# A change to a kernel

A Trainium2 kernel in raw Bass. Each change is traced through the code before it is run; then its result is given, and at the end why.

## The inputs

From the reference program:

~~~python
D_MODEL = 1024
BATCH = 1
SEQ = 256
DEPTH = 2
EPS = 1e-5
HEAD_DIM = 64
SSD_HEADS = 8
SSD_WIDTH = SSD_HEADS * HEAD_DIM
SSD_GROUPS = 2
SSD_STATE = 128
SSD_CHUNK = 128
CONV_K = 4
XBC_WIDTH = SSD_WIDTH + 2 * SSD_GROUPS * SSD_STATE
MOBA_HEADS = 4
MOBA_WIDTH = MOBA_HEADS * HEAD_DIM
MOBA_BLOCK = 256
MOBA_TOPK = 3
MOBA_QBLOCK = 64
SWA_HEADS = 4
SWA_KV_HEADS = 2
SWA_WIDTH = SWA_HEADS * HEAD_DIM
SWA_KV_WIDTH = SWA_KV_HEADS * HEAD_DIM
SWA_WINDOW = 128
SWA_BLOCK = 128
MIX_WIDTH = SSD_WIDTH + MOBA_WIDTH + SWA_WIDTH
N_IN = SSD_WIDTH + XBC_WIDTH + SSD_HEADS + 3 * MOBA_WIDTH + SWA_WIDTH + 2 * SWA_KV_WIDTH
PEER_HEADS = 8
PEER_TOPK = 16
PEER_NKEYS = 128
PEER_EXPERTS = PEER_NKEYS * PEER_NKEYS
PEER_DKEY = 256
PEER_HALF = PEER_DKEY // 2
PEER_CHUNK = 128
NSA_HEADS = 8
NSA_HEAD_DIM = 64
NSA_KV_HEADS = 2
NSA_GROUP = NSA_HEADS // NSA_KV_HEADS
NSA_WIDTH = NSA_HEADS * NSA_HEAD_DIM
KV_WIDTH = NSA_KV_HEADS * NSA_HEAD_DIM
CMP_LEN = 32
CMP_STRIDE = 16
def setup_inputs(seed=0):
    out = dict(first_inputs(seed))
    for name, value in second_inputs(seed + 1).items():
        if name != "x":
            out[name + "_2"] = value
    return out
def setup_inputs(seed=0):
    import zlib
    import numpy as np
    out = dict(_drawn_inputs(seed))
    spreads = {}
    factors = {'norm2_g': 2.884,
     'conv_b': 4.935,
     'ssd_norm_g': 3.953,
     'moba_norm_g': 4.514,
     'swa_sinks': 3.444,
     'swa_norm_g': 4.372,
     'ffn1_pre_g_2': 2.911,
     'ffn1_post_g_2': 3.714,
     'nsa_out_g_2': 3.427,
     'ret_gn_g_2': 6.096,
     'mix_post_g_2': 3.098,
     'xa_pre_g_2': 3.483,
     'xa_post_g_2': 3.343,
     'ffn2_pre_g_2': 5.3,
     'ffn2_post_g_2': 7.359}
    for name, (base, spread) in spreads.items():
        noise = np.random.default_rng([zlib.crc32(name.encode()), seed]).standard_normal(out[name].shape)
        drawn = base * np.exp(spread * noise) if base else spread * noise
        out[name] = __import__('jax').numpy.asarray(drawn.astype(out[name].dtype))
    for name, factor in factors.items():
        out[name] = (out[name] * factor).astype(out[name].dtype)
    return out
~~~

## The kernel

This version passes the check below. Parts that the changes do not touch are left out, as marked.

~~~python
from contextlib import ExitStack
import concourse.bass as bass
import numpy as np
from concourse import mybir
F32 = mybir.dt.float32
F32R = mybir.dt.float32r
U32 = mybir.dt.uint32
ALU = mybir.AluOpType
ACT = mybir.ActivationFunctionType
AX = mybir.AxisListType
P = 128
DEPTH = 2
D = 1024
T = 256
TT = T // P
KC = D // P
# ... lines 17 to 22 left out
LOWEST = -3.0e38
# ... lines 24 to 39 left out
C_ID, C_STRICT, C_KEEP, C_CAUS, C_BAND, C_IOTA, C_END = np.cumsum([0, 128, 128, 384, 256, 384, 128]).tolist()
# ... lines 41 to 44 left out
K2 = dict(zip(["f1", "mix", "xa", "mem", "f2", "pe", "w2", "end"], np.cumsum([0, 8, 8, 8, 8, 8, 32, 256]).tolist()))
# ... lines 46 to 56 left out
    def fill(self, name, n, bank=None, times=1):
# ... lines 58 to 95 left out
    for hf in range(2):
# ... lines 97 to 146 left out
class At:
# ... lines 148 to 151 left out
    def bank(self, name, i=0):
        return self.ps[:, self.plan.fills[name, i][0], :]
# ... lines 154 to 156 left out
    def free(self, name, i=0, it=0):
        b, n = self._use(name, i, it)
        return self.be[b], n + 1
    def filled(self, name, i=0, it=0):
        b, n = self._use(name, i, it)
        return self.bf[b], n + 1
# ... lines 163 to 165 left out
    def fill_sem(self, name, i=0):
        return self.bf[self.plan.fills[name, i][0]]
# ... lines 168 to 180 left out
    def used_sem(self, name, i):
        return self.tu[self.plan.tiles[name, i] % RING]
# ... lines 183 to 186 left out
class Parted:
# ... lines 188 to 196 left out
    def split_free(self, r):
        return self._used[r % 2], 2 * self.turn + (r // 2 + 1)
    def used_sem(self, r):
        return self._used[r % 2]
# ... lines 201 to 208 left out
def two_mixers_and_peer_then_nsa_retention_memory(nc, a, out):
    first = plan_first()
    mid = Plan([DEPTH * c for c in first.count], 0)
# ... lines 212 to 215 left out
    with ctx:
        def sb(name, n, dt=F32):
            return ctx.enter_context(nc.sbuf_tensor(name, [P, n], dt))
        def sem(name):
            return ctx.enter_context(nc.semaphore(name))
# ... lines 221 to 227 left out
        mod = sb("mod", 6 * D)
# ... lines 229 to 232 left out
        hT = ctx.enter_context(nc.sbuf_tensor("hT", [P, KC, T], F32))
        cst = sb("cst", C_END)
        rowp = sb("rowp", R1["end"])
        colp = sb("colp", K2["end"])
# ... lines 237 to 247 left out
        def S(name):
            if name not in signals:
                signals[name] = sem(name)
            return signals[name]
        def at(plan, l):
            return At(plan, l, banks_filled, banks_emptied, tiles_landed, tiles_used, ps, ring)
# ... lines 254 to 257 left out
        def part(plan, l, name, i, after=0):
            n = plan.parts[name, i] + after
            return parted(l * plan.turns + (plan.turn_base + n // 4)), n % 4
        ident = cst[:, C_ID:C_ID + P]
# ... lines 262 to 313 left out
        hT_up = parts_at("hT_upper", [P, KC, T], hT_at)
# ... lines 315 to 321 left out
        hT2 = hT_up, parts_at("hT2_lower", [P, KC, T], work_at + 4 * 12288)
# ... lines 323 to 335 left out
        gr = view(work, 6144, 1024, "p (a n) -> p a n", a=TT)
# ... lines 337 to 358 left out
        SS, RR, RS = st[:, 0:8], st[:, 8:16], st[:, 16:24]
# ... lines 360 to 370 left out
        def _(sp):
# ... lines 372 to 374 left out
            def experts_over(e, slot):
# ... lines 376 to 378 left out
                elif slot < RING:
                    sp.wait_ge(*e.split_free(0))
                    sp.wait_ge(*e.split_free(1))
                sp.sem_inc(S("held"), 1)
# ... lines 383 to 388 left out
            with sp.Fori(0, DEPTH) as l:
# ... lines 390 to 396 left out
                sp.sem_inc(S("held"), 1)
# ... lines 398 to 412 left out
        def _(g):
            for b in range(8):
                g.sem_inc(banks_emptied[b], 1)
            for s in range(RING):
                g.sem_inc(tiles_used[s], 1)
            g.sem_inc(S("first_done"), 1)
            g.sem_inc(S("second_done"), 1)
            for r in range(4):
                g.sem_inc(raw_parted[r], 1)
            for s in range(2):
                g.sem_inc(parts_used[s], 1)
# ... lines 424 to 427 left out
            with g.Fori(0, DEPTH) as l:
# ... lines 429 to 431 left out
                for hf in range(2):
                    with g.Fori(0, GROUPS // 2) as it:
                        for b in range(2):
                            g.wait_ge(S("marked"), l * 64 + it * 2 + (32 * hf + b + 1))
# ... lines 436 to 440 left out
                    with g.Fori(0, TURNS) as it:
                        e = experts(l, hf, it)
                        lower_turn(e)
            with g.Fori(0, DEPTH * second.turns) as it:
                lower_turn(parted(it + second.turn_base))
# ... lines 446 to 459 stand in the diff
                e_, r = part(k.plan, l, name, i)
                pe.wait_ge(*e_.parted(r))
                pe.wait_ge(*k.free(name, i))
# ... lines 463 to 468 left out
                m.then_inc(k.fill_sem(name, i), 1)
                pe.drain().then_inc(e_.used_sem(r), 1)
            def parts_by_token(k, l, name, tile, fill, tiles=2, chunks=KC, cols=NBLK, src=hT2):
                for t in range(TT):
                    pe.wait_ge(*k.free(name, fill + t))
                for i in range(tiles):
# ... lines 475 to 477 left out
                    for t in range(TT):
# ... lines 479 to 484 left out
                        if i == tiles - 1:
                            m.then_inc(k.fill_sem(name, fill + t), 1)
                    if i == tiles - 1:
                        pe.drain().then_inc(e_.used_sem(r), 1)
                    else:
                        m.then_inc(e_.used_sem(r), 1)
            def scores(k, name, i, q, kt):
                pe.wait_ge(*k.free(name, i))
                b = k.bank(name, i)
                mm(b[:, 0:P], q[:, 0:P], kt[:, 0:P], start=True, stop=True, skip_group_check=True)
                mm(b[:, P:3 * P], q[:, P:T], kt, start=True, stop=True, skip_group_check=True)\
                    .then_inc(k.fill_sem(name, i), 1)
            def turn(k, name, i, src):
                pe.wait_ge(*k.free(name, i))
                for j in range(3):
                    m = nc.tensor.transpose(k.bank(name, i)[:, j * P:(j + 1) * P], src[:, j * P:(j + 1) * P], ident)
                m.then_inc(k.fill_sem(name, i), 1)
# ... lines 502 to 507 left out
            with pe.Fori(0, DEPTH) as l:
                k = at(first, l)
                for i in range(12):
                    pe.wait_ge(*k.landed("ada", i))
                    pe.wait_ge(*k.free("ada", i))
# ... lines 513 to 516 left out
                    if i == 0:
                        pe.wait_ge(S("mod_bias"), l * 16 + 16)
                        pe.sem_inc(S("held"), 1)
                    mm(k.bank("ada", i), ones[0:1, :], ada_bias[:, i * NBLK:(i + 1) * NBLK], start=False, stop=False)
                    pe.wait_ge(S("ada_acc"), l * 12 + (i + 1))
# ... lines 522 to 529 stand in the diff
                for i in range(2, 10):
                    parts_by_feature(k, l, "win", i, src=hT1)
# ... lines 532 to 543 left out
                for t in range(TT):
                    pe.wait_ge(*k.free("xs", t))
# ... lines 546 to 548 left out
                    m.then_inc(k.fill_sem("xs", t), 1)
                for g_ in range(2):
                    pe.wait_ge(*k.free("cb", g_))
# ... lines 552 to 554 left out
                    mm(b[:, T:3 * P], conv[:, 4 + g_, P:T], conv[:, 6 + g_, P:T], start=True, stop=True,
                       skip_group_check=True).then_inc(k.fill_sem("cb", g_), 1)
# ... lines 557 to 559 left out
                pe.wait_ge(*k.free("mO"))
# ... lines 561 to 567 left out
                m.then_inc(k.fill_sem("mO"), 1)
# ... lines 569 to 571 left out
                pe.wait_ge(*k.free("sO"))
# ... lines 573 to 578 left out
                m.then_inc(k.fill_sem("sO"), 1)
                def seg(i):
                    name, j = ("seg01", i) if i < 2 else ("seg", i - 2)
                    pe.wait_ge(S("seg_in"), l * SSD_H + (i + 1))
                    pe.wait_ge(*k.free(name, j))
# ... lines 584 to 586 left out
                    mm(b[:, T:3 * P], Aseg[:, i % 2, P:2 * P], tri, start=True, stop=True, skip_group_check=True)\
                        .then_inc(k.fill_sem(name, j), 1)
# ... lines 589 to 595 left out
                pe.wait_ge(*k.free("y", 0))
                pe.wait_ge(*k.free("y", 1))
                for i in range(SSD_H):
                    ssd_y(i)
                    if i + 2 < SSD_H:
# ... lines 601 to 614 stand in the diff
                    parts_by_feature(k, l, "wq", i, src=hT1)
                for i in range(8):
                    pe.wait_ge(*k.emptied("wq", i))
                for i in range(8):
                    t, hp = i // 4, i % 4
                    pe.wait_ge(*k.free("s", i))
                    for j in range(4):
                        c = 4 * hp + j
                        key = colp[:, K1["k1" if j % 2 == 0 else "k2"]:][:, 0:P]
                        m = mm(k.bank("s", i)[:, j * P:(j + 1) * P], qT[:, c, t * P:(t + 1) * P], key,
                               start=True, stop=True, skip_group_check=True)
                    m.then_inc(k.fill_sem("s", i), 1)
                pe.wait_ge(S("chosen"), l + 1)
                for i in range(2):
                    pe.wait_ge(*k.free("eT", i))
# ... lines 630 to 632 left out
                    m.then_inc(k.fill_sem("eT", i), 1)
                for hf in range(2):
                    with pe.Fori(0, GROUPS // 2) as it:
                        for b in range(2):
                            pe.wait_ge(S("hotA"), l * 64 + it * 2 + (32 * hf + b + 1))
                            pe.wait_ge(S("hotB"), l * 64 + it * 2 + (32 * hf + b + 1))
                            for j in range(2):
                                pe.wait_ge(*k.free(f"G{hf}", 2 * b + j, it))
# ... lines 641 to 645 left out
                                m.then_inc(k.fill_sem(f"G{hf}", 2 * b + j), 1)
                    if hf == 0:
                        for i in range(4):
                            pe.wait_ge(*k.free("acc", i))
                            mm(k.bank("acc", i), zeros, cst[:, 0:NBLK], start=True, stop=False,
                               skip_group_check=True)
                    with pe.Fori(0, TURNS) as it:
                        x_ = experts(l, hf, it)
                        for u in range(2):
                            pe.wait_ge(*x_.parted(u))
                            pe.wait_ge(*k.free(f"U{hf}", u, it))
                            for e in range(2):
                                for p_, (w, src) in enumerate(three_passes(hT1)):
                                    w = w[:, u, :].rearrange("p (c n) -> p c n", c=KC)
                                    for c in range(KC):
                                        m = mm(k.bank(f"U{hf}", u)[:, e * T:(e + 1) * T],
                                               w[:, c, e * P:(e + 1) * P], src[:, c, :],
# ... lines 663 to 669 stand in the diff
                            for w, src in three_passes((hid_up, hid_lo)):
                                w = w[:, u, :].rearrange("p (c n) -> p c n", c=2)
                                for c in range(2):
                                    for t in range(TT):
                                        for dh in range(2):
# ... lines 675 to 691 stand in the diff
                        parts_by_feature(k, l, f + "gu", i)
                    for i in range(FC - 8, FC):
                        pe.wait_ge(*k.emptied(f + "gu", i))
# ... lines 695 to 702 stand in the diff
                    parts_by_feature(k, l, "nin", i)
                parts_by_token(k, l, "nin", 10, 10)
# ... lines 705 to 707 left out
                pe.wait_ge(*k.free("hid"))
                for i in range(4):
# ... lines 710 to 718 left out
                    if i == 3:
                        m.then_inc(k.fill_sem("hid"), 1)
                        pe.drain().then_inc(e_.used_sem(r), 1)
                    else:
                        m.then_inc(e_.used_sem(r), 1)
                pe.wait_ge(*k.free("hidT"))
                pe.wait_ge(*k.emptied("hid"))
                pe.sem_inc(S("held"), 1)
# ... lines 727 to 729 left out
                m.then_inc(k.fill_sem("hidT"), 1)
                pe.wait_ge(*k.free("kc"))
# ... lines 732 to 742 left out
                m.then_inc(k.fill_sem("kc"), 1)
                pe.wait_ge(*k.free("cS"))
# ... lines 745 to 755 left out
                m.then_inc(k.fill_sem("cS"), 1)
# ... lines 757 to 762 left out
                def all_values(name, exp_signal, c0):
# ... lines 764 to 766 left out
                    pe.wait_ge(*k.free(name + "O", 0))
                    pe.wait_ge(*k.free(name + "O", 1))
# ... lines 769 to 774 left out
                    pe.drain().then_inc(k.fill_sem(name + "O", 0), 1)
                    pe.drain().then_inc(k.fill_sem(name + "O", 1), 1)
                all_scores("wS", 2)
                pe.wait_ge(S("cprob"), l + 1)
                pe.wait_ge(*k.free("cPT"))
                for j in range(4):
                    m = nc.tensor.transpose(k.bank("cPT")[:, j * P:(j + 1) * P], cPad[:, j * P:(j + 1) * P], ident)
                m.then_inc(k.fill_sem("cPT"), 1)
                pe.wait_ge(*k.emptied("cPT"))
                for t in range(TT):
                    pe.wait_ge(*k.free("cO", t))
# ... lines 786 to 789 left out
                    m.then_inc(k.fill_sem("cO", t), 1)
                all_values("w", "wexp", 2 * HD)
                all_scores("lS", 0)
                for i in range(RH):
                    pe.wait_ge(*k.free("rS", i))
                    b = k.bank("rS", i)
                    mm(b[:, 0:T], kr[:, i, 0:P], qr[:, i, :], start=True, stop=True, skip_group_check=True)
                    mm(b[:, T:3 * P], kr[:, i, P:T], qr[:, i, P:T], start=True, stop=True, skip_group_check=True)\
                        .then_inc(k.fill_sem("rS", i), 1)
                all_values("l", "lexp", 0)
                pe.wait_ge(*k.free("rO", 0))
                pe.wait_ge(*k.free("rO", 1))
                for i in range(RH):
                    pe.wait_ge(*k.emptied("rS", i))
                    c = slice(i * P, (i + 1) * P)
# ... lines 805 to 818 stand in the diff
                for i in (0, 2):
                    parts_by_token(k, l, "xv", i, i, src=memT2)
                for i in range(4):
                    pe.wait_ge(*k.emptied("xT", i))
# ... lines 823 to 827 left out
                for i in range(XH):
                    pe.wait_ge(*k.emptied("xq", i))
                    pe.wait_ge(*k.free("xS", i))
# ... lines 831 to 834 left out
                    m.then_inc(k.fill_sem("xS", i), 1)
                for i in range(XH):
                    pe.wait_ge(S("xprob"), l * XH + (i + 1))
                    pe.wait_ge(*k.free("xPT", i))
# ... lines 839 to 841 left out
                    m.then_inc(k.fill_sem("xPT", i), 1)
                for i in range(XH):
                    pe.wait_ge(*k.emptied("xPT", i))
                    pe.wait_ge(*k.free("xO", i))
# ... lines 846 to 851 left out
                    m.then_inc(k.fill_sem("xO", i), 1)
# ... lines 853 to 858 left out
        def _(act):
            f = nc.scalar.activation
            def root(tag, value):
                act.wait_ge(S(tag + "_inv_var"), value)
                f(RS, RR, ACT.Sqrt).then_inc(S(tag + "_rstd"), 1)
            def take(k, name, i, dst, func=ACT.Copy, src=None, **kw):
                act.wait_ge(*k.filled(name, i))
                f(dst, k.bank(name, i) if src is None else src, func, **kw).then_inc(k.empty_sem(name, i), 1)
            def softmax_exp(buf, heads, neg, total, ready, value, done):
                act.wait_ge(S(ready), value)
                for i in range(heads):
                    for t in range(TT):
                        s = buf[:, i, 0:P] if t == 0 else buf[:, i, P:3 * P]
# ... lines 872 to 880 stand in the diff
                    if plan.parts[name, i] + 2 < len(plan.parts):
                        upper_part(*part(plan, l, name, i, after=2))
            def upper_tokens(k, name, signal):
                for i in range(4):
                    act.wait_ge(*k.filled(name, i))
                    f(hT_up[:, 2 * i:2 * i + 2, :].rearrange("p c t -> p (c t)"), k.bank(name, i), ACT.Copy)\
                        .then_inc(S(signal), 1)
# ... lines 888 to 892 left out
            with act.Fori(0, DEPTH) as l:
# ... lines 894 to 925 left out
                f(stat(72, 16), stat(56, 16), ACT.Exp, scale=-1.0).then_inc(S("sp_exp"), 1)
# ... lines 927 to 952 left out
                for hf in range(2):
                    if hf == 1:
                        act.wait_ge(S("gated"), l * 64 + 32)
                    with act.Fori(0, GROUPS // 2) as it:
                        for b in range(4):
                            act.wait_ge(*k.filled(f"G{hf}", b, it))
                            f(G[:, bass.ds(it * 16 + 4 * b, 4), :],
                              k.bank(f"G{hf}", b).rearrange("p (t a i) -> p t a i", t=4, a=2)[:, :, 0, :],
                              ACT.Copy).then_inc(S("gates_up"), 1)
# ... lines 962 to 968 stand in the diff
                                f(gact[:, u, :, :], k.bank(f"U{hf}", u), ACT.Gelu).then_inc(k.empty_sem(f"U{hf}", u), 1)
            act.wait_ge(S("first_done"), DEPTH + 1)
            act.dma_start(h[:, :, :], a["mem"][0].rearrange("(a p) n -> p a n", a=TT)).then_inc(S("mem_in"), 16)
            act.dma_start(mod[:, 0:D], a["final_g"].rearrange("(o n) -> o n", o=1).broadcast_to([P, D]))\
# ... lines 973 to 976 left out
            act.dma_start(mod[:, R2["end"]:R2["end"] + 484], a["const2"][:, C2["cbias"]:C2["ret"]])\
                .then_inc(S("const2_in"), 16)
            root("mid", 1)
            root("mid", 2)
            k = at(mid, 0)
            for i in (1, 3):
                take(k, "mT", i, memnT[:, 2 * i:2 * i + 2, :])
            with act.Fori(0, DEPTH) as l:
# ... lines 985 to 990 stand in the diff
                act.wait_ge(S("mid_done"), 1)
                act.dma_start(mod[:, 0:R2["end"]], a["row2"][bass.ds(l, 1), :].broadcast_to([P, R2["end"]]))\
# ... lines 993 to 1000 stand in the diff
                        if i >= 4:
# ... lines 1002 to 1008 left out
                        take(k, name + "d", i, h[:, i % 2, (i // 2) * NBLK:(i // 2 + 1) * NBLK])
# ... lines 1010 to 1015 stand in the diff
                ahead("nin", 2, 2)
# ... lines 1017 to 1022 left out
                for t in range(TT):
                    take(k, "nin", 12 + t, gr[:, t, :], ACT.Silu)
                ahead("nin", 14, 2)
                for t in range(TT):
                    act.wait_ge(*k.filled("nin", 14 + t))
# ... lines 1028 to 1031 left out
                act.wait_ge(*k.filled("hid"))
# ... lines 1033 to 1039 left out
                for i in range(NSA_H):
                    if i == 0:
                        act.wait_ge(*k.filled("wO", 1))
# ... lines 1043 to 1045 left out
                upper_tokens(k, "oT", "upper2")
                for i in range(4):
                    if i % 2 == 0:
                        ahead("nout", i, 2)
# ... lines 1050 to 1055 stand in the diff
                for i in range(4):
                    if i % 2 == 0:
                        ahead("xv", i, 2)
                    take(k, "xv", i, vx[:, i % 2, (i // 2) * NBLK:(i // 2 + 1) * NBLK])
                for i in range(4):
                    ahead("xq", i)
                    take(k, "xq", i, qx[:, 2 * i:2 * i + 2, :], scale=(2 * P) ** -0.5)
# ... lines 1063 to 1079 left out
        def _(v):
# ... lines 1081 to 1084 left out
            def rstd(tag, value, eps):
# ... lines 1086 to 1089 left out
                v.wait_ge(S(tag + "_rstd"), value)
            def take(k, name, i, dst, src=None, scale=1.0):
                v.wait_ge(*k.filled(name, i))
                v.tensor_scalar(dst, k.bank(name, i) if src is None else src, scale, None, ALU.mult)\
                    .then_inc(k.empty_sem(name, i), 1)
            def masked_max(k, name, i, bias, buf, heads, top):
                v.wait_ge(*k.filled(name, i))
                v.sem_inc(S("held"), 1)
                for t in range(TT):
                    c = slice(0, P) if t == 0 else slice(P, 3 * P)
                    j = top + t * heads + i
                    m = v.tensor_tensor_reduce(out=buf[:, i, c], in0=k.bank(name, i)[:, c], in1=bias[:, c],
                                               scale=1.0, scalar=LOWEST, op0=ALU.add, op1=ALU.max,
# ... lines 1103 to 1111 left out
            def lower_tokens(k, name, lower_, signal, before):
                for i in range(4):
                    v.wait_ge(S(signal), before + (i + 1))
# ... lines 1115 to 1122 left out
            with v.Fori(0, DEPTH) as l:
# ... lines 1124 to 1126 left out
                def normed(g0, value):
                    mean_squares([(x[:, t, :], h[:, t, :]) for t in range(TT)], [D] * TT)
                    rstd("one", value, EPS1)
                    for t in range(TT):
                        v.scalar_tensor_tensor(out=h[:, t, :], in0=x[:, t, :], scalar=RS[:, t:t + 1],
                                               in1=rowp[:, g0:g0 + D], op0=ALU.mult, op1=ALU.mult)
                    v.drain()
                def modulated(shift, signal):
                    for t in range(TT):
                        v.scalar_tensor_tensor(out=h[:, t, :], in0=mod[:, shift + D:shift + 2 * D], scalar=1.0,
# ... lines 1137 to 1144 stand in the diff
                        v.wait_ge(S("x_in"), 16)
                        v.sem_inc(S("held"), 1)
# ... lines 1147 to 1149 left out
                    acc = mod[:, i * NBLK:(i + 1) * NBLK]
# ... lines 1151 to 1197 left out
                v.tensor_scalar(y, u, 1.0, None, ALU.add).then_inc(S("sp_one"), 1)
# ... lines 1199 to 1228 left out
                for t in range(TT):
                    v.wait_ge(*k.filled("xs", t))
# ... lines 1231 to 1237 left out
                for g_ in range(2):
                    v.wait_ge(*k.filled("cb", g_))
                    v.tensor_tensor(cbm[:, g_, :], k.bank("cb", g_)[:, 0:384], keep, ALU.mult)\
                        .then_inc(k.empty_sem("cb", g_), 1)
                def seg_in(i):
                    if i >= 2:
                        v.wait_ge(*k.filled("seg01" if i < 4 else "seg", i - 2 if i < 4 else i - 4))
# ... lines 1245 to 1258 left out
                for name, c0, rc in (("mO", 512, 232), ("sO", 768, 240)):
                    v.wait_ge(*k.filled(name))
# ... lines 1261 to 1273 left out
                for t in range(TT):
                    v.wait_ge(*k.filled("y", t))
# ... lines 1276 to 1285 left out
                for j, (t, c0, n, _) in enumerate(parts[2:]):
                    v.tensor_tensor_reduce(out=tmpA[:, j // 2, (j % 2) * 256:(j % 2 + 1) * 256],
                                           in0=h[:, t, c0:c0 + n], in1=h[:, t, c0:c0 + n], scale=1.0 / n, scalar=0.0,
                                           op0=ALU.mult, op1=ALU.add, accum_out=SS[:, 2 + j:3 + j])
                rstd("one", l * 3 + 2, EPS1)
# ... lines 1291 to 1297 stand in the diff
                        if name == "wout" and i % 2 == 0:
                            ahead("wout", i, 2)
# ... lines 1300 to 1302 left out
                        v.wait_ge(*k.filled(name, i))
                        v.tensor_tensor(tmpA[:, i % 2, :], k.bank(name, i), mod[:, gate0:][:, c], ALU.mult)\
# ... lines 1305 to 1319 left out
                v.sem_inc(S("held"), 1)
# ... lines 1321 to 1373 left out
                for hf in range(2):
                    if hf == 1:
                        for r in range(2):
                            v.wait_ge(*experts(l, 1, 0).split_free(r))
                        v.sem_inc(S("held"), 1)
                    def spread(it, b):
                        v.wait_ge(*k.filled(f"G{hf}", 2 * b + 1, it - 1))
# ... lines 1381 to 1385 left out
                    def collect(it, b):
                        for j in range(2):
                            v.wait_ge(S("gates_up"), l * 128 + it * 4 + (64 * hf + 2 * b + j + 1))
                            both = k.bank(f"G{hf}", 2 * b + j).rearrange("p (t a i) -> p t a i", t=4, a=2)
                            g_ = G[:, bass.ds(it * 16 + (8 * b + 4 * j), 4), :]
                            v.tensor_tensor(g_, g_, both[:, :, 1, :], ALU.add)\
                                .then_inc(k.empty_sem(f"G{hf}", 2 * b + j), 1)
# ... lines 1393 to 1401 left out
                    with v.Fori(0, TURNS) as it:
                        e = experts(l, hf, it)
                        for r in range(4):
                            v.wait_ge(*e.upper(r))
                            lower_part(v, r, slice(0, PART // 2))
                            if r >= 2:
                                u = r - 2
                                v.wait_ge(*k.emptied(f"U{hf}", u, it))
# ... lines 1410 to 1420 left out
            mean_squares([(x[:, t, :], scr[:, 2048 + t * D:2048 + (t + 1) * D]) for t in range(TT)], [D] * TT)
            rstd("mid", 1, EPS1)
            for t in range(TT):
                v.scalar_tensor_tensor(out=x[:, t, :], in0=x[:, t, :], scalar=RS[:, t:t + 1], in1=mod[:, 0:D],
                                       op0=ALU.mult, op1=ALU.mult)
            v.drain()
# ... lines 1427 to 1434 stand in the diff
            for i in (1, 3):
                v.wait_ge(*k.emptied("mT", i))
# ... lines 1437 to 1440 left out
            with v.Fori(0, DEPTH) as l:
                k = at(second, l)
# ... lines 1443 to 1445 left out
                    lower_of(*part(second, l, "f1gu", n))
                def pre_norm(value, n):
# ... lines 1448 to 1463 stand in the diff
                                                       scalar=colp[:, g0 + c:g0 + c + 1],
                                                       in1=hT2[0][:, c, :].bitcast(F32), op0=ALU.mult,
                                                       op1=ALU.subtract)
                        m.then_inc(k.empty_sem(name, i), 1)
                def post_norm(name, value, g0, factor):
                    for i in range(4):
                        v.wait_ge(*k.emptied(name, i))
                    mean_squares([(h[:, t, :], scr[:, 2048 + t * D:2048 + (t + 1) * D]) for t in range(TT)], [D] * TT)
                    rstd("two", value, EPS2)
                    for t in range(TT):
                        v.scalar_tensor_tensor(out=h[:, t, :], in0=h[:, t, :], scalar=RS[:, t:t + 1],
                                               in1=mod[:, g0:g0 + D], op0=ALU.mult, op1=ALU.mult)
                    v.drain()
                    for t in range(TT):
                        v.scalar_tensor_tensor(out=x[:, t, :], in0=h[:, t, :], scalar=factor, in1=x[:, t, :],
                                               op0=ALU.mult, op1=ALU.add)
# ... lines 1480 to 1486 stand in the diff
                        v.wait_ge(*k.filled(name + "gu", i + 1))
                        gate_, up_ = sgate[:, i // 2 % 2, :], k.bank(name + "gu", i + 1)
# ... lines 1489 to 1495 left out
                    post_norm(name + "d", l * 10 + (r + 1), R2[name], 0.5)
# ... lines 1497 to 1503 stand in the diff
                    ahead("nin", i)
                    v.wait_ge(*k.filled("nin", i))
# ... lines 1506 to 1529 left out
                v.wait_ge(*k.filled("hidT"))
# ... lines 1531 to 1537 left out
                v.wait_ge(*k.filled("kc"))
# ... lines 1539 to 1547 left out
                v.wait_ge(*k.filled("cS"))
                v.tensor_tensor(cS, k.bank("cS")[:, 0:240], cb3, ALU.add).then_inc(k.empty_sem("cS"), 1)
# ... lines 1550 to 1564 left out
                def maxima(name, top, signal):
# ... lines 1566 to 1568 left out
                    v.tensor_scalar(stat(top + 16, 16), stat(top, 16), -1.0, None, ALU.mult).then_inc(S(signal), 1)
# ... lines 1570 to 1575 left out
                def combine(name, br):
                    for t in range(TT):
                        v.wait_ge(*k.filled(name, t))
# ... lines 1579 to 1590 left out
                v.wait_ge(*k.filled("cO", 1))
# ... lines 1592 to 1597 left out
                v.wait_ge(*k.filled("wPT", NSA_H - 1))
                combine("wO", 2)
                maxima("lS", 72, "lmax")
                for i in range(RH):
                    v.wait_ge(*k.filled("rS", i))
# ... lines 1603 to 1615 left out
                for t in range(TT):
                    v.wait_ge(*k.filled("rO", t))
                    v.tensor_copy(h[:, t, 512:D], k.bank("rO", t)).then_inc(k.empty_sem("rO", t), 1)
# ... lines 1619 to 1637 left out
                for t in range(TT):
                    v.tensor_tensor(ro[t], ro[t], column(RS[:, 4 * t:4 * t + 4], P), ALU.mult)
                v.drain()
                for t in range(TT):
                    v.tensor_tensor(h[:, t, 512:D], h[:, t, 512:D], mod[:, R2["ret"]:R2["ret"] + 512], ALU.mult)
# ... lines 1643 to 1650 stand in the diff
                pre_norm(l * 10 + 7, 2)
                for c in range(KC):
                    v.tensor_scalar(memT2[0][:, c, :], memnT[:, c, :], colp[:, K2["mem"] + c:K2["mem"] + c + 1], None,
                                    ALU.mult)
                v.drain()
                for c in range(KC):
                    m = v.scalar_tensor_tensor(out=memT2[1][:, c, :], in0=memnT[:, c, :],
# ... lines 1658 to 1664 stand in the diff
                    v.wait_ge(*k.filled("xS", i))
                    v.tensor_reduce(stat(264 + 2 * i, 2), k.bank("xS", i).rearrange("p (t n) -> p t n", t=TT), AX.X,
# ... lines 1667 to 1735 left out
def kernel(**inputs):
# ... lines 1737 to 1741 left out
    for l in range(DEPTH):
# ... lines 1743 to 1761 left out
        q, kc, vc, ks, vs, kw, vw, ga, qr, kr, vr, gr = np.split(w, np.cumsum([512] + [128] * 6 + [24] + [512] * 3), 1)
# ... lines 1763 to 1789 left out
~~~

## The check

Each version is built for the chip and then run in the instruction-level simulator with its race detector on. The run must end, and the outputs must be finite and agree with the reference within bounds. A version can fail by a data race, a semaphore race, a deadlock, NaN or inf, wrong values, a read of memory that it has not written, or a refusal by the build. The simulator fills memory that was never written with NaN and refuses most reads of bytes that still belong to an earlier tile. The race detector takes semaphore waits and drains, with what follows from them, as order. Queue order serves between TensorE's matmuls and transposes, except in the row-tile case below; on another engine it does not order a compute instruction's write after an earlier compute instruction's read, whatever the distance. It also counts as data races, when nothing orders them, two engines on one PSUM bank and 32-partition quadrant, reads included; two matmuls from different row tiles of one tiling mode into one bank and quadrant; and two Pool instructions in which different Q7 cores both read or both write the same 16 partitions, the cores being counted from each operand's start partition. A wait on an engine's compute instruction covers its earlier compute instructions. Most reads of SBUF or PSUM bytes last written under another tensor's name are refused, padding included.

## Change 1, to the kernel above

~~~diff
--- before.py
+++ after.py
@@ -446,14 +446,19 @@
         @block.tensor
         def _(pe):
             mm = nc.tensor.matmul
-            def transposes(k, name, src):
-                for i in range(4):
-                    pe.wait_ge(*k.free(name, i))
-                    for j in range(4):
-                        c, t = 2 * i + j // 2, j % 2
-                        m = nc.tensor.transpose(k.bank(name, i)[:, j * P:(j + 1) * P],
-                                                src[:, t, c * P:(c + 1) * P], ident)
-                    m.then_inc(k.fill_sem(name, i), 1)
+            def transposes(k, name, src, signal, value):
+                for t in range(TT):
+                    pe.wait_ge(S(signal), value + (t + 1))
+                    pe.sem_inc(S("held"), 1)
+                    for i in range(4):
+                        if t == 0:
+                            pe.wait_ge(*k.free(name, i))
+                        for e in range(2):
+                            c = 2 * i + e
+                            m = nc.tensor.transpose(k.bank(name, i)[:, (2 * e + t) * P:(2 * e + t + 1) * P],
+                                                    src[:, t, c * P:(c + 1) * P], ident)
+                        if t == TT - 1:
+                            m.then_inc(k.fill_sem(name, i), 1)
             def three_passes(src):
                 return (lower, src[0]), (upper, src[1]), (upper, src[0])
             def parts_by_feature(k, l, name, i, src=hT2):
@@ -522,8 +527,7 @@
                     mm(k.bank("ada", i), ones, mod[:, i * NBLK:(i + 1) * NBLK], start=False, stop=True)\
                         .then_inc(k.fill_sem("ada", i), 1)
                     pe.drain().then_inc(k.used_sem("ada", i), 1)
-                pe.wait_ge(S("h1"), l + 1)
-                transposes(k, "hT", h)
+                transposes(k, "hT", h, "h1", l * TT)
                 for i in range(4):
                     pe.wait_ge(*k.emptied("hT", i))
                 parts_by_token(k, l, "win", 0, 0, src=hT1)
@@ -601,14 +605,12 @@
                         seg(i + 2)
                 pe.drain().then_inc(k.fill_sem("y", 0), 1)
                 pe.drain().then_inc(k.fill_sem("y", 1), 1)
-                pe.wait_ge(S("ycat"), l + 1)
-                transposes(k, "yT", h)
+                transposes(k, "yT", h, "ycat", l * TT)
                 for i in range(4):
                     pe.wait_ge(*k.emptied("yT", i))
                 parts_by_token(k, l, "wout", 0, 0, src=hT1)
                 parts_by_token(k, l, "wout", 2, 2, src=hT1)
-                pe.wait_ge(S("h2"), l + 1)
-                transposes(k, "h2T", h)
+                transposes(k, "h2T", h, "h2", l * TT)
                 for i in range(4):
                     pe.wait_ge(*k.emptied("h2T", i))
                 for i in range(8):
@@ -663,7 +665,6 @@
                                                start=(p_ == 0 and c == 0), stop=(p_ == 2 and c == KC - 1),
                                                skip_group_check=True)
                             m.then_inc(k.fill_sem(f"U{hf}", u), 1)
-                            pe.drain().then_inc(x_.used_sem(u), 1)
                         for u in range(2):
                             pe.wait_ge(*x_.parted(2 + u))
                             pe.wait_ge(S("gated"), l * 64 + it * 2 + (32 * hf + u + 1))
@@ -675,17 +676,15 @@
                                             m = mm(k.bank("acc", 2 * t + dh), src[:, u, c, t * P:(t + 1) * P],
                                                    w[:, c, dh * NBLK:(dh + 1) * NBLK], start=False, stop=False,
                                                    skip_group_check=True)
-                            m.then_inc(x_.used_sem(2 + u), 1)
+                            m.then_inc(x_.used_sem(2 + u), 2)
                 for i in range(4):
                     mm(k.bank("acc", i)[:, 0:2], zeros, cst[:, 0:2], start=False, stop=True,
                        skip_group_check=True).then_inc(k.fill_sem("acc", i), 1)
-            pe.wait_ge(S("memn"), 1)
-            transposes(at(mid, 0), "mT", h)
+            transposes(at(mid, 0), "mT", h, "memn", 0)
             with pe.Fori(0, DEPTH) as l:
                 k = at(second, l)
                 def ffn(f, n):
-                    pe.wait_ge(S("pre2"), l * 4 + (n + 1))
-                    transposes(k, f + "T", h)
+                    transposes(k, f + "T", h, "pre2", (l * 4 + n) * TT)
                     for i in range(4):
                         pe.wait_ge(*k.emptied(f + "T", i))
                     for i in range(FC):
@@ -695,8 +694,7 @@
                     for nb in range(2):
                         parts_by_token(k, l, f + "d", 6 * nb, 2 * nb, tiles=6, chunks=FC, src=hid2)
                 ffn("f1", 0)
-                pe.wait_ge(S("pre2"), l * 4 + 2)
-                transposes(k, "nT", h)
+                transposes(k, "nT", h, "pre2", (l * 4 + 1) * TT)
                 for i in range(4):
                     pe.wait_ge(*k.emptied("nT", i))
                 for i in range(10):
@@ -805,14 +803,12 @@
                     three_blocks(k.bank("rO", 0)[:, c], k.bank("rO", 1)[:, c], rS[:, i, :], vr[:, 0, c], vr[:, 1, c])
                 pe.drain().then_inc(k.fill_sem("rO", 0), 1)
                 pe.drain().then_inc(k.fill_sem("rO", 1), 1)
-                pe.wait_ge(S("ocat"), l + 1)
-                transposes(k, "oT", h)
+                transposes(k, "oT", h, "ocat", l * TT)
                 for i in range(4):
                     pe.wait_ge(*k.emptied("oT", i))
                 parts_by_token(k, l, "nout", 0, 0)
                 parts_by_token(k, l, "nout", 2, 2)
-                pe.wait_ge(S("pre2"), l * 4 + 3)
-                transposes(k, "xT", h)
+                transposes(k, "xT", h, "pre2", (l * 4 + 2) * TT)
                 pe.wait_ge(S("memT"), l + 1)
                 for i in range(4):
                     parts_by_feature(k, l, "xk", i, src=memT2)
@@ -872,9 +868,9 @@
                         j = t * heads + i
                         m = f(s, s, ACT.Exp, bias=st[:, neg + j:neg + j + 1], accum_out=st[:, total + j:total + j + 1])
                 m.then_inc(S(done), 1)
-            def upper_part(e, r):
+            def upper_part(e, r, used=None):
                 act.wait_ge(*e.landed(r))
-                act.wait_ge(*e.split_free(r))
+                act.wait_ge(*(used or e.split_free(r)))
                 f(upper[:, r % 2, :], raw[:, r, :], ACT.Copy).then_inc(upper_ready, 1)
             def parts_ahead(plan, l, name, first_, n):
                 for i in range(first_, first_ + n):
@@ -962,7 +958,7 @@
                     with act.Fori(0, TURNS) as it:
                         e = experts(l, hf, it)
                         for r in range(4):
-                            upper_part(e, r)
+                            upper_part(e, r, k.filled(f"U{hf}", r - 2, it) if r >= 2 else None)
                             if r >= 2:
                                 u = r - 2
                                 act.wait_ge(*k.filled(f"U{hf}", u, it))
@@ -985,6 +981,14 @@
                 k = at(second, l)
                 for n in range(2):
                     upper_part(*part(second, l, "f1gu", n))
+                def upper_gains(name, g0):
+                    for i in range(4):
+                        act.wait_ge(*k.filled(name, i))
+                        act.sem_inc(S("held"), 1)
+                        for c in (2 * i, 2 * i + 1):
+                            m = f(hT_up[:, c, :], k.bank(name, i)[:, (c % 2) * T:(c % 2 + 1) * T], ACT.Copy,
+                                  scale=colp[:, g0 + c:g0 + c + 1])
+                        m.then_inc(S("upper_gain"), 1)
                 def ahead(name, first_, n=1):
                     parts_ahead(second, l, name, first_, n)
                 act.wait_ge(S("second_done"), l + 1)
@@ -993,8 +997,11 @@
                     .then_inc(S("par2_in"), 16)
                 act.dma_start(colp[:, 0:K2["end"]], a["col2"][bass.ds(l, 1)].rearrange("o p n -> p (o n)"))\
                     .then_inc(S("par2_in"), 16)
+                act.wait_ge(S("par2_in"), l * 32 + 32)
+                act.sem_inc(S("held"), 1)
                 def ffn(name, r):
                     root("two", l * 10 + r)
+                    upper_gains(name + "T", K2[name])
                     for i in range(0, FC, 2):
                         ahead(name + "gu", i)
                         act.wait_ge(*k.filled(name + "gu", i))
@@ -1010,6 +1017,7 @@
                     root("two", l * 10 + (r + 1))
                 ffn("f1", 1)
                 root("two", l * 10 + 3)
+                upper_gains("nT", K2["mix"])
                 for i in range(2):
                     ahead("nin", i)
                     take(k, "nin", i, qn[:, 2 * i:2 * i + 2, :], scale=HD ** -0.5)
@@ -1050,6 +1058,7 @@
                     take(k, "nout", i, h[:, i % 2, (i // 2) * NBLK:(i // 2 + 1) * NBLK])
                 root("two", l * 10 + 6)
                 root("two", l * 10 + 7)
+                upper_gains("xT", K2["xa"])
                 for i in range(4):
                     ahead("xk", i)
                     take(k, "xk", i, kx[:, 2 * i:2 * i + 2, :])
@@ -1137,8 +1146,8 @@
                                                in1=h[:, t, :], op0=ALU.add, op1=ALU.mult)
                     v.drain()
                     for t in range(TT):
-                        m = v.tensor_tensor(h[:, t, :], h[:, t, :], mod[:, shift:shift + D], ALU.add)
-                    m.then_inc(S(signal), 1)
+                        v.tensor_tensor(h[:, t, :], h[:, t, :], mod[:, shift:shift + D], ALU.add)\
+                            .then_inc(S(signal), 1)
                 for i in range(12):
                     if i == RING:
                         v.wait_ge(S("par1_in"), l * 32 + 32)
@@ -1291,7 +1300,7 @@
                 for j, (t, c0, n, g0) in enumerate(parts):
                     m = v.scalar_tensor_tensor(out=h[:, t, c0:c0 + n], in0=h[:, t, c0:c0 + n], scalar=RS[:, j:j + 1],
                                                in1=rowp[:, g0:g0 + n], op0=ALU.mult, op1=ALU.mult)
-                m.then_inc(S("ycat"), 1)
+                m.then_inc(S("ycat"), TT)
                 lower_tokens(k, "yT", hT1[1], "upper1", l * 12 + 4)
                 def add_gated(name, gate0, bank_of):
                     for i in range(4):
@@ -1427,8 +1436,7 @@
             mean_squares([(h[:, t, :], scr[:, 2048 + t * D:2048 + (t + 1) * D]) for t in range(TT)], [D] * TT)
             rstd("mid", 2, EPS2)
             for t in range(TT):
-                m = v.tensor_scalar(h[:, t, :], h[:, t, :], RS[:, t:t + 1], None, ALU.mult)
-            m.then_inc(S("memn"), 1)
+                v.tensor_scalar(h[:, t, :], h[:, t, :], RS[:, t:t + 1], None, ALU.mult).then_inc(S("memn"), 1)
             k = at(mid, 0)
             for i in (0, 2):
                 take(k, "mT", i, memnT[:, 2 * i:2 * i + 2, :])
@@ -1448,16 +1456,12 @@
                     mean_squares([(x[:, t, :], h[:, t, :]) for t in range(TT)], [D] * TT)
                     rstd("two", value, EPS2)
                     for t in range(TT):
-                        m = v.tensor_scalar(h[:, t, :], x[:, t, :], RS[:, t:t + 1], None, ALU.mult)
-                    m.then_inc(S("pre2"), 1)
-                def gains(name, g0):
+                        v.tensor_scalar(h[:, t, :], x[:, t, :], RS[:, t:t + 1], None, ALU.mult)\
+                            .then_inc(S("pre2"), 1)
+                def gains(name, g0, value):
                     for i in range(4):
-                        v.wait_ge(*k.filled(name, i))
+                        v.wait_ge(S("upper_gain"), value + (i + 1))
                         v.sem_inc(S("held"), 1)
-                        for c in (2 * i, 2 * i + 1):
-                            v.tensor_scalar(hT2[0][:, c, :], k.bank(name, i)[:, (c % 2) * T:(c % 2 + 1) * T],
-                                            colp[:, g0 + c:g0 + c + 1], None, ALU.mult)
-                        v.drain()
                         for c in (2 * i, 2 * i + 1):
                             m = v.scalar_tensor_tensor(out=hT2[1][:, c, :],
                                                        in0=k.bank(name, i)[:, (c % 2) * T:(c % 2 + 1) * T],
@@ -1480,7 +1484,7 @@
                     v.drain()
                 def ffn(name, n, r):
                     pre_norm(l * 10 + r, n)
-                    gains(name + "T", K2[name])
+                    gains(name + "T", K2[name], (l * 4 + n) * 4)
                     for i in range(0, FC, 2):
                         ahead(name + "gu", i, 2)
                         v.wait_ge(*k.emptied(name + "gu", i))
@@ -1497,7 +1501,7 @@
                 v.wait_ge(S("par2_in"), l * 32 + 32)
                 ffn("f1", 0, 1)
                 pre_norm(l * 10 + 3, 1)
-                gains("nT", K2["mix"])
+                gains("nT", K2["mix"], l * 16 + 4)
                 ahead("nin", 0, 2)
                 for s in range(2):
                     i = 2 + s
@@ -1643,8 +1647,7 @@
                 v.drain()
                 for t in range(TT):
                     v.wait_ge(*k.emptied("nin", 12 + t))
-                    m = v.tensor_tensor(h[:, t, 512:D], h[:, t, 512:D], gr[:, t, :], ALU.mult)
-                m.then_inc(S("ocat"), 1)
+                    v.tensor_tensor(h[:, t, 512:D], h[:, t, 512:D], gr[:, t, :], ALU.mult).then_inc(S("ocat"), 1)
                 lower_tokens(k, "oT", hT2[1], "upper2", l * 8)
                 ahead("nout", 0, 4)
                 post_norm("nout", l * 10 + 6, R2["mix"], 1.0)
@@ -1658,7 +1661,7 @@
                                                scalar=colp[:, K2["mem"] + c:K2["mem"] + c + 1],
                                                in1=memT2[0][:, c, :].bitcast(F32), op0=ALU.mult, op1=ALU.subtract)
                 m.then_inc(S("memT"), 1)
-                gains("xT", K2["xa"])
+                gains("xT", K2["xa"], l * 16 + 8)
                 for name in ("xk", "xv", "xq"):
                     ahead(name, 0, 4)
                 for i in range(XH):
~~~

### Trace

1. The hunks, in order.
 - PE `transposes`: the `t` loop moves outermost. It waits `signal >= value + t + 1`, takes four fills at once, and increments each fill semaphore only at t = 1.
 - PE callers for hT, yT, h2T, mT, f1/f2 T, nT, oT and xT: their single wait is replaced by the per-token one.
 - PE experts: the drain with `used_sem(u)` goes, and `used_sem(2 + u)` rises by 2.
 - ACT `upper_part`: optional `used` wait. In experts, r = 2, 3 wait on `filled(U, r - 2, it)`.
 - ACT `upper_gains`: new; reads banks and `colp`, writes `hT_up`, increments new semaphore `upper_gain`. There is also a new ACT wait on `par2_in`.
 - DVE: h1, h2, memn, pre2 and ocat rise once per token; ycat rises by TT. `gains` loses its upper half and drain, and waits on `upper_gain`.

2. Columns of `transposes`. The old code had j = 0..3 with c = 2i + j//2 and t = j%2, so the column block is j = 2e + t. The new block is `(2 * e + t) * P` with c = 2i + e. For i = 3, t = 1, e = 1 this is c = 7, block 3, as before. All four blocks of each bank are written once. The fill increment sits on e = 1, t = 1. The t = 0 transposes precede it on PE, and the Trainium skill's TensorE page states that matmuls start and complete in program order, so the fill semaphore covers all four blocks. fp32 transposes with the first flag clear bits and not data, so block 0 survives the writing of block 1.

3. Could four open fills deadlock? At t = 0 PE waits `free(name, 0..3)` without having filled any. If two of the four shared a bank, the second free would need an emptying that cannot come. The bank choice is in `Plan.fill`, whose body is left out. `fill(self, name, n, bank=None, times=1)` and the eight initial `banks_emptied` increments show eight banks. "acc" and the "rO"/"wO" pairs also hold several fills open. Nothing printed puts two of the four in one bank, so this stays unseen and not a finding.

4. Signal counts. h1: `modulated` adds 1 per token, 2 per layer; PE waits l*2 + 1 and l*2 + 2, so 1, 2 at l = 0 and 3, 4 at l = 1. h2 is the same. ycat adds 2 on its last instruction, so both waits pass together. memn: waits 1, 2 against two increments. ocat: 2 per layer. pre2: 2 per `pre_norm`, four per layer; the bases (l*4 + n)*2 with n = 0..3 give 0, 2, 4, 6, then 8 at l = 1. Each semaphore is raised by DVE alone among printed lines, so no other increment can meet the waits.

5. Does the early t = 0 read race with DVE? With pre2 = value + 1, PE reads `h[:, 0, :]` while DVE writes `h[:, 1, :]`: disjoint bytes. `modulated` drains before the final add, so only the t = 1 add is still running. For ocat, PE reads all of `h[:, 0, :]`, the 0:512 part included. That part's writer is in omitted lines; a DVE writer is earlier on the queue and a wait covers earlier instructions. In the ocat loop, t = 0 waits `emptied("nin", 12)` before reading `gr[:, 0, :]`, so its operand is complete.

6. Experts, counting by hand. `split_free(r)` waits `_used[r % 2] >= 2 * turn + (r // 2 + 1)`, starting from 1. Turn 0: r = 0 needs 1, which is there. The old r = 2 needed 2. Now the count stays 1 until `m.then_inc(x_.used_sem(2 + u), 2)` makes it 3, so any remaining `split_free(2)` wait in an expert turn would hang. ACT, the printed waiter, no longer uses it: r = 2 waits `filled(U, 0, it)`. DVE's loop waits `e.upper(r)`, and its hf = 1 wait uses r in 0..1. SP uses `split_free(0)` and `split_free(1)`. Turn 1, r = 0 needs 3: met. A middle turn 10 needs 21 = 1 + 2*10. The last turn leaves the same total as before, so later `parted` turns stay aligned. Pool's `lower_turn` body is left out; whether it waits there cannot be seen.

7. Is `filled(U, u, it)` a sufficient release of `upper[:, u]` and `lower[:, u]`? The increment is on the last of the three passes for part u, and all earlier PE reads complete before it. ACT then overwrites `upper[:, r % 2]` and raises `upper_ready`. DVE writes `lower` only after `e.upper(r)`, so it inherits the order. Part 2 + u is released by the last accumulate matmul, after all its reads. Progress: PE fills U0 and U1 from parts 0 and 1, which ACT prepared before its r = 2 wait; no cycle.

8. Are increments of 2 legal? The overview says compute semaphores step by 1, while the language text says they can increment by 1. Raising by 2 is a small doubt. Numerically it meets every wait, and no exact-equality wait is printed.

9. `upper_gains` operands. Input is PSUM, output SBUF `hT_up`, scale a `[128,1]` fp32 pointer; the Trainium skill's ScalarE page allows scale as a per-partition pointer and PSUM input. `upper_tokens` already writes `hT_up` with Copy from a bank, so the output type is accepted. hT2 is `hT_up, parts_at("hT2_lower", ...)`, so DVE and PE read the same tensor name that ACT writes.

10. Order around `upper_gains`. ACT waits `filled(name, i)`; the transposes behind it follow earlier PE reads of hT2 in queue order, and their `pre2` wait covers earlier DVE reads of `hT2[0]`. So the overwrite is ordered. DVE waits `upper_gain >= value + i + 1`. Bases: f1 0, nT 4, xT 8, f2 12, then 16 at l = 1; ACT makes four increments per call in the same order. The increment is on the second Copy of the bank, so DVE starts on bank i only after ACT has left it; with distinct banks, ACT on bank i + 1 does not collide. `empty_sem` is raised by DVE afterwards, so PE reuse waits for both. The removed drain guarded a DVE write-then-read that now crosses engines.

11. `colp`. ACT issues two DMAs of 16 each and waits l*32 + 32: 32 at l = 0, 64 at l = 1, so both have landed before the scale is read. At l = 1 the DMA overwrites `colp` that ACT read in l = 0; ACT first waits `second_done >= l + 1`. Pool's `g.sem_inc(S("second_done"), 1)` gives only the first count; the incrementer that brings it to 2 is left out. If it is DVE at layer end, DVE has waited every `upper_gain`, which closes the reuse.

12. ACT blocking. In xT, ACT waits in `upper_gains` for PE, PE for pre2, and DVE raises pre2 after `root("two", l * 10 + 7)`, which ACT has already run. DVE then writes memT2 and enters gains. The f1 and nT chains have the same shape, so no loop of waits appears.

13. Weighing. No certain fault was met. The riskiest new access is ACT writing `hT_up` and reading banks shared with DVE, closed by `m.then_inc(S("upper_gain"), 1)` and the DVE wait on it. Remaining doubts are the unseen bank plan, Pool's `lower_turn`, and the steps of 2. The forecast is a pass, with deadlock the next likeliest outcome.

Verdict before the run: it passes the check (chance of passing: 82 in 100).

### Result

The version passed the check.

## Why change 1 passed

A near version deadlocked:

~~~text
DeadlockException: Deadlock detected!
simulate(): machine quiescent with 10 timeline(s) still parked — deadlock:
  Core 0: ACT waits for an instruction of its own.
  The program has branches, so an instruction said to be still to come may never run.
  Core 0: ACT is stuck at I-9478 (EventSemaphore, just after kernel.py:874): par2_in (Sem190) is 0 and must be >= 32. ACT I-9487 (DMACopy, kernel.py:998) would add 16, but comes 4 instructions after this wait, on the same engine; 1 more instruction would add to it.
[cut]
~~~

From that version to this one:

~~~diff
--- before.py
+++ after.py
@@ -982,6 +982,4 @@
                 for n in range(2):
                     upper_part(*part(second, l, "f1gu", n))
-                act.wait_ge(S("par2_in"), l * 32 + 32)
-                act.sem_inc(S("held"), 1)
                 def upper_gains(name, g0):
                     for i in range(4):
@@ -1000,4 +998,6 @@
                 act.dma_start(colp[:, 0:K2["end"]], a["col2"][bass.ds(l, 1)].rearrange("o p n -> p (o n)"))\
                     .then_inc(S("par2_in"), 16)
+                act.wait_ge(S("par2_in"), l * 32 + 32)
+                act.sem_inc(S("held"), 1)
                 def ffn(name, r):
                     root("two", l * 10 + r)
~~~

The new wait on `par2_in` was one place where this could break. `upper_gains` reads `colp` as a scale on ACT, so ACT must know that the parameters have landed. ACT itself issues both loads that raise `par2_in`, 16 each.

In the passing version `act.wait_ge(S("par2_in"), l * 32 + 32)` stands after both `dma_start` calls. The two loads add 32 per layer, so the total is 32 at l = 0 and 64 at l = 1. The wait passes before any `upper_gains` call uses the scale.

The near version puts the same wait ahead of them, right after the two `upper_part` calls. ACT then waits at l = 0 for 32 while the count is 0. The message says this: I-9478 is stuck, and I-9487, which would add 16, "comes 4 instructions after this wait, on the same engine", with one more instruction to add. Moving the wait, with the `held` increment behind it, is the only difference between the two versions.

The rule comes from the message and the code: an engine cannot pass a wait whose only increments it issues later itself. A program with this order would likely hang on a chip too (not run).

The other handoff is kept by `m.then_inc(S("upper_gain"), 1)` and DVE's wait on it before it reads `hT2[0]` and the bank.

The trace in hindsight. The forecast was right. Step 11 decided the place the near version broke: "ACT issues two DMAs of 16 each and waits l*32 + 32". It gives the right order but does not mention that reversing it would block ACT on itself, and step 13 ranked a different access as riskiest.



Step 3 rested on the unseen bank plan, step 6 on the unseen body of `lower_turn`, and step 11 on the unseen later incrementer of `second_done`. The f2 counts in steps 4 and 10 rest on a call in left-out lines. The pass settles these, and step 8's increments of 2, for the simulator only.

To carry over. When a change adds a wait on an engine for data loaded by that same engine's DMAs, check that the wait stands after every DMA that must raise the semaphore, counting the first loop trip.
